# A change to a kernel

A Trainium2 kernel in Tile. Each change is traced through the code before it is run; then its result is given, and at the end why.

## The inputs

From the reference program:

~~~python
D_MODEL = 1024
BATCH = 1
SEQ = 256
DEPTH = 1
D_MIX = D_MODEL
D_A = D_MIX // 2
D_B = D_MIX - D_A
N_HEADS_A = 8
HEAD_DIM_A = D_A // N_HEADS_A
N_GROUPS_B = 8
GROUP_DIM_B = D_B // N_GROUPS_B
CHUNK = 128
CONV_WIDTH = 31
D_IN = 2 * D_A + 2 * D_B
D_FF = -(-8 * D_MODEL // (3 * 256)) * 256
N_MOD = 6
EPS = 1e-6
CHUNK_2 = 64
MIX_WIDTH = D_MODEL
POOL_WIDTH = MIX_WIDTH // 2
POOL_WINDOWS = (2, 4, 8, 16)
POOL_GROUP = POOL_WIDTH // len(POOL_WINDOWS)
ATTN_HEADS = 8
HEAD_DIM = (MIX_WIDTH - POOL_WIDTH) // ATTN_HEADS
ATTN_WIDTH = ATTN_HEADS * HEAD_DIM
IDX_HEADS = 8
IDX_DIM = 64
TOPK_MAX = 256
Q_BLOCK = 128
ROPE_THETA = 10000.0
MEM_TOKENS = 256
MEM_HEADS = 4
MEM_HEAD_DIM = 128
MEM_WIDTH = MEM_HEADS * MEM_HEAD_DIM
N_GROUPS = 4
EXPERTS_PER_GROUP = 8
EXPERT_FF = 256
TOP_K_EXPERTS = 2
OFF_POOL = 0
OFF_Q = OFF_POOL + POOL_WIDTH
OFF_K = OFF_Q + ATTN_WIDTH
OFF_V = OFF_K + ATTN_WIDTH
OFF_QI = OFF_V + ATTN_WIDTH
OFF_KI = OFF_QI + IDX_HEADS * IDX_DIM
def setup_inputs(seed=0):
    out = dict(first_inputs(seed))
    for name, value in second_inputs(seed + 1).items():
        if name != "x":
            out[name + "_2"] = value
    return out
def setup_inputs(seed=0):
    import zlib
    import numpy as np
    out = dict(_drawn_inputs(seed))
    spreads = {}
    factors = {'a_ln_g': 3.538,
     'a_ln_b': 6.143,
     'b_conv_b': 2.86,
     'b_gn_b': 3.435,
     'mix_norm_2': 3.475,
     'pool_scale_2': 3.772,
     'q_norm_2': 8.0,
     'k_norm_2': 8.0,
     'idx_k_norm_2': 3.271,
     'xattn_norm_2': 8.0,
     'mem_norm_2': 8.0,
     'xattn_q_norm_2': 8.0,
     'xattn_k_norm_2': 8.0,
     'ffn_norm_2': 3.016,
     'router_group_b_2': 3.31,
     'router_expert_b_2': 6.293}
    for name, (base, spread) in spreads.items():
        noise = np.random.default_rng([zlib.crc32(name.encode()), seed]).standard_normal(out[name].shape)
        drawn = base * np.exp(spread * noise) if base else spread * noise
        out[name] = __import__('jax').numpy.asarray(drawn.astype(out[name].dtype))
    for name, factor in factors.items():
        out[name] = (out[name] * factor).astype(out[name].dtype)
    return out
~~~

## The kernel

This version passes the check below. Parts that the changes do not touch are left out, as marked.

~~~python
import numpy as np
import concourse.bass as bass
import concourse.tile as tile
from concourse import mybir
F32 = mybir.dt.float32
F32R = mybir.dt.float32r
I32 = mybir.dt.int32
U32 = mybir.dt.uint32
AF = mybir.ActivationFunctionType
ALU = mybir.AluOpType
AX = mybir.AxisListType
T, D, DA, DF = 256, 1024, 512, 2816
KT = D // 128
# ... lines 14 to 18 left out
VEC = [
    ("c", 8), ("norm1_g", 8), ("b_u", 4), ("b_val", 4), ("b_gate", 4), ("taps", 4 * TAPS),
    ("conv_b", 4), ("gn_g", 4), ("gn_b", 4), ("on_a", 4), ("on_b", 4), ("norm2_g", 8),
    ("ada_b", 48), ("adaf_b", 16), ("norm_f_g", 8), ("mix_norm", 8), ("pool_scale", 4),
    ("q_norm", 1), ("k_norm", 1), ("ik_norm", 1), ("xn", 8), ("mn", 8), ("xq_norm", 1),
    ("xk_norm", 1), ("fn", 8),
# ... lines 25 to 69 left out
def layout(v):
# ... lines 71 to 84 left out
    vec = {
        "c": cols(g["c"]), "norm1_g": cols(g["norm1_g"]), "b_u": cols(b_in[0:512]),
# ... lines 87 to 94 left out
        "xn": cols(g["xattn_norm_2"]), "mn": cols(g["mem_norm_2"]),
        "xq_norm": cols(g["xattn_q_norm_2"]), "xk_norm": cols(g["xattn_k_norm_2"]),
# ... lines 97 to 110 left out
    for name, arg in PLAN:
# ... lines 112 to 118 left out
        elif name == "in_gv":
# ... lines 120 to 142 left out
        elif name == "mk":
            full(rowk(wkv[:, 0:512]))
        elif name == "mv":
# ... lines 146 to 169 left out
    out = {
        "xt": fm(g["x"][0]), "mt": fm(g["mem_2"][0]), "cv": cv, "cst": constants(), "cosin": rope_tables(),
        "stream": stream,
        "wr": wr.reshape(KT, 128, 40).transpose(1, 0, 2), "br": br,
# ... lines 174 to 176 left out
def plan():
    p = [("mk", 0), ("mv", 0)] + [("ada", i) for i in range(4)]
    p += [("in_gv", 0), ("in_gv", 1), ("misc", 0), ("in_v", 0), ("in_u", 0)]
# ... lines 180 to 195 left out
RAW = ("mk", "mv")
SPLIT = ("in_gv", "in_v", "in_u", "mk", "mv", "out", "fin", "fout", "in2", "in2v", "out2", "wq", "wo")
# ... lines 198 to 202 left out
CONV_PE = (3,)
# ... lines 204 to 215 left out
class View:
# ... lines 217 to 225 left out
    def unsqueeze(self, d):
        return self._step(np.expand_dims(self.arr, d), "unsqueeze", (d,), {})
# ... lines 228 to 231 left out
    def rearrange(self, pattern, **sizes):
        left, right = ([t.split() for t in s.replace("(", " ( ").replace(")", " ) ").split("\n")]
                       for s in pattern.split("->"))
# ... lines 235 to 287 left out
def cost(eng, name, args, kw):
# ... lines 289 to 294 left out
    if eng == "tensor":
        mv = kw["in_"] if name == "transpose" else kw["rhs"]
        n = 128 if name == "transpose" else mv.free()
        fast = any(s[0] == "bitcast" for s in mv.steps)
# ... lines 299 to 301 left out
    if eng == "scalar":
        c = (0.05 if src.buf.pool == "B" else 0.094) + n / 1.2e3
        c += 0.093 * sum(isinstance(kw.get(k), View) for k in ("scale", "bias", "accum_out"))
# ... lines 305 to 317 left out
class Recorder:
    READS = ("in_", "in0", "in1", "lhsT", "rhs", "identity", "scalar", "scalar1", "scalar2",
             "scale", "bias", "in_max", "in_values", "in_to_replace")
# ... lines 321 to 365 left out
    def access(self, op, view, write):
        b = view.buf
# ... lines 368 to 375 left out
        e = view.extent()
        if b.pool == "B":
            e = (0, 128, 0, 512)
        full = write and (b.pool == "B" or view.free() == e[3] - e[2])
# ... lines 380 to 396 left out
    def plan(self, prio):
# ... lines 398 to 402 left out
        since, freed, users, holder, after = {}, {}, {}, {}, []
# ... lines 404 to 435 left out
        while len(order) < n:
# ... lines 437 to 460 left out
            for b in op.new:
                if b not in place:
                    free = slots[b.pool]
                    k = place[b] = min((s, i) for i, s in enumerate(free) if s is not None)[1]
# ... lines 465 to 590 left out
def _build(tc, a, out, dbg, ctx):
# ... lines 592 to 601 left out
    V, S, G, PE, SY = (Engine(rec, e) for e in ("vector", "scalar", "gpsimd", "tensor", "sync"))
    buf = rec.buf
    def view(reg, lo, *dims, dt=F32):
        return rec.part(reg, lo, *dims, dt=dt)
    def Reg():
        return buf("R", CHW)
    def fixed(n, name, dt=F32, constant=True):
        return rec.fixed(const.tile([128, n], dt, name=name), n, constant)
    def small(*dims):
        return buf("s", *dims)
    def show(name, ap):
        if dbg is not None and name in dbg:
            SY.dma_start(out=dbg[name], in_=ap)
# ... lines 615 to 619 left out
    def ahead(name, arg, part=0, parts=1):
        if part == 0:
            loads[name, arg] = Reg()
        n = size(name, arg)
        o, lo, hi = offs[name, arg], n * part // parts, n * (part + 1) // parts
        SY.dma_start(out=loads[name, arg][:, lo:hi],
                     in_=a["stream"][o:o + 128 * n].rearrange("(p n) -> p n", p=128)[:, lo:hi])
    def take(name, arg, parts=1):
        if (name, arg) not in loads:
            for i in range(parts):
                ahead(name, arg, i, parts)
        return loads.pop((name, arg))
    rx = Reg()
    xt = view(rx, 0, KT, T)
    km = view(rx, 2048, 4, T)
    vm = view(rx, 3072, 2, 512)
    mt = view(rx, 2048, KT, T)
    cv, cst = fixed(NV, "cv"), fixed(NC_, "cst")
    SY.dma_start(out=cv, in_=a["cv"])
    SY.dma_start(out=cst[:, 0:132], in_=a["cst"][:, 0:132])
    SY.dma_start(out=xt, in_=a["xt"])
    for pool, n in (("P", 2048), ("P", 2048), ("T", T)):
        rec.host(pool, Reg(), n)
    small_pool = ["T"]
    def col(name, j=0):
        o = VOFF[name] + j
        return cv[:, o:o + 1]
# ... lines 647 to 652 left out
    inv_d = fixed(1, "inv_d")
    G.memset(inv_d, 1.0 / D)
    inv_a = fixed(1, "inv_a")
    G.memset(inv_a, 1.0 / DA)
    inv_h = fixed(1, "inv_h")
    G.memset(inv_h, 1.0 / 128)
# ... lines 659 to 661 left out
    for p in PLAN:
# ... lines 663 to 669 left out
        elif p[0] == "in_gv":
            if p[1]:
                order += [(("in_gv", i), 2 * m + k) for m in range(2) for i in range(2)
# ... lines 673 to 676 left out
    def piece(name):
        p, k = order.pop(next(i for i, (p, _) in enumerate(order) if p[0] == name))
# ... lines 679 to 684 left out
        S.activation(out=b[:, 0], in_=src, func=AF.Copy)
        V.tensor_tensor(out=b[:, 1], in0=src, in1=b[:, 0], op=ALU.subtract)
        return b[:, 0], b[:, 1]
    def bank():
        return buf("B", 512)
# ... lines 690 to 694 left out
    def mm(ps, ls, rs, start, stop):
        for i in range(len(ls)):
            for j in range(len(rs) - i):
                last = i == len(ls) - 1
                PE.matmul(out=ps, lhsT=ls[i], rhs=rs[j], start=start and i + j == 0,
# ... lines 700 to 702 left out
    def dense(name, act_):
        w = piece(name)
        ps = bank()[:, 0:T]
        for k in range(KT):
            mm(ps, at(w, slice(None), slice(128 * k, 128 * k + 128)), at(act_, slice(None), k),
               k == 0, k == KT - 1)
        return ps
    def dense4(name, act_, pieces=range(4), ps=None):
        if not ps:
            two = [bank(), bank()]
            ps = [b[:, T * i:T * i + T] for b in two for i in range(2)]
        for i in pieces:
            w = piece(name)
            for kk in range(2):
                k = 2 * i + kk
                for n in range(4):
                    c = slice(512 * kk + 128 * n, 512 * kk + 128 * n + 128)
                    mm(ps[n], at(w, slice(None), c), at(act_, slice(None), k),
                       k == 0 and n % 2 == 0, k == KT - 1)
        return ps
    def moving(name, act_):
        ps = [bank(), bank()]
        for i in range(4):
            w = piece(name)
            for kk in range(2):
                k = 2 * i + kk
                c = slice(512 * kk, 512 * kk + 512)
                for t in range(2):
                    mm(ps[t], at(act_, slice(None), k, slice(128 * t, 128 * t + 128)),
                       at(w, slice(None), c), k == 0, k == KT - 1)
        return ps
# ... lines 734 to 744 left out
    def pair(reg, kt=KT, lo=0):
        return (view(reg, lo, kt, T, dt=F32R), view(reg, lo + kt * T, kt, T, dt=F32R))
    def split(dst, k, src, scale=None, bias=None):
        ah, al = dst
        if scale is not None:
            S.activation(out=ah[:, k], in_=src, func=AF.Copy, scale=scale)
            V.scalar_tensor_tensor(out=al[:, k], in0=src, scalar=scale, in1=ah[:, k],
                                   op0=ALU.mult, op1=ALU.subtract)
        elif bias is not None:
            S.activation(out=ah[:, k], in_=src, func=AF.Identity, bias=bias)
            V.scalar_tensor_tensor(out=al[:, k], in0=src, scalar=bias, in1=ah[:, k],
                                   op0=ALU.add, op1=ALU.subtract)
        else:
            S.activation(out=ah[:, k], in_=src, func=AF.Copy)
            V.tensor_tensor(out=al[:, k], in0=src, in1=ah[:, k], op=ALU.subtract)
    def small3(n, nm, dt=F32):
        return Recorder.shaped(fixed(2 * n, nm, dt, False), (2, n))
    def ta(nm="ta"):
        return buf(small_pool[0], T)
    def tb(nm="tb"):
        return buf(small_pool[0], T)
    class Sums:
        def __init__(self):
            self.acc, self.n = [], 0
        def add(self, src):
            i = self.n % 2
            self.n += 1
            if self.n <= 2:
                self.acc.append(buf(small_pool[0], T))
            acc = self.acc[i]
            if self.n <= 2:
                S.activation(out=acc, in_=src, func=AF.Square)
                return
            q = buf(small_pool[0], T)
            S.activation(out=q, in_=src, func=AF.Square)
            (G, V)[i].tensor_tensor(out=acc, in0=acc, in1=q, op=ALU.add)
    def rstd(out_, in_):
        S.activation(out=out_, in_=in_, func=AF.Sqrt, bias=eps[0:in_.shape[0], 0:1])
        V.reciprocal(out=out_, in_=out_)
    def square(r):
        r2 = small(2)
        V.tensor_tensor(out=r2, in0=r, in1=r, op=ALU.mult)
        return r2
    def rstd_by(out_, in_, r, r2):
        shape = [128, 2, in_.shape[2]]
        V.tensor_tensor(out=out_, in0=in_, in1=r2[:].unsqueeze(2).to_broadcast(shape), op=ALU.mult)
        rstd(out_, out_)
        V.tensor_tensor(out=out_, in0=out_, in1=r[:].unsqueeze(2).to_broadcast(shape), op=ALU.mult)
    def norm_col(accs, inv):
        ps = bank()
        for t in range(2):
            for i, acc in enumerate(accs):
                PE.matmul(out=ps[:, t:t + 1], lhsT=acc[:, 128 * t:128 * t + 128], rhs=inv,
                          start=(i == 0), stop=(i == len(accs) - 1))
        r = small(2)
        rstd(r, ps[:, 0:2])
        return r
    def norm_bc(r):
        dg = buf(small_pool[0], 2, 128)
        ps = bank()
        for t in range(2):
            V.tensor_scalar(out=dg[:, t], in0=ident, scalar1=r[:, t:t + 1], scalar2=None,
                            op0=ALU.mult)
            PE.matmul(out=ps[:, 128 * t:128 * t + 128], lhsT=ones, rhs=dg[:, t], start=True,
                      stop=True)
        return ps[:, 0:T]
    def head_cols(sqs, by=None):
        n = len(sqs)
        ps = bank()
        p3 = ps[:, 0:4 * n].rearrange("p (t g) -> p t g", t=2)
        for t in range(2):
            for j in range(n):
                PE.matmul(out=p3[:, t, 2 * j:2 * j + 2], lhsT=sqs[j][:, 128 * t:128 * t + 128],
                          rhs=cs("half"), start=True, stop=True)
        r = small(2, 2 * n)
        if by:
            rstd_by(r, p3, *by)
# ... lines 822 to 824 left out
    def head_rows(r):
        ps = bank()
        rt = tb("rt")[0:8]
        for t in range(2):
            PE.transpose(out=ps[0:8, 128 * t:128 * t + 128], in_=r[:, t, 0:8], identity=ident)
        S.activation(out=rt, in_=ps[0:8, 0:T], func=AF.Copy)
        return rt
    def head_bc(rt, j):
        ps = bank()[:, 0:T]
        PE.matmul(out=ps, lhsT=cs("sel", 128 * j, 128 * j + 128, rows=8), rhs=rt, start=True,
                  stop=True)
        return ps
    ca = fixed(KT, "ca")
    S.activation(out=ca, in_=cv[:, VOFF["c"]:VOFF["c"] + 8], func=AF.Silu)
    cond = fixed(64, "cond")
    r1 = Reg()
    caw = view(r1, 3192, KT, 35)
    G.memset(caw, 0.0)
    V.tensor_copy(out=caw[:, :, 3], in_=ca)
    def ada_cols(c, n, step, s, sums):
        p2 = bank()
        for b in range(4):
            PE.matmul(out=p2[:, 4 * b:4 * b + n], lhsT=s[:, 128 * b:128 * b + 128], rhs=sums,
                      start=True, stop=True)
        o = VOFF["ada_b"]
        to, by = (v.rearrange("p (i b) -> p i b", b=4)[:, c:c + step * (n - 1) + 1:step]
                  for v in (cond, cv[:, o:o + 64]))
        V.tensor_tensor(out=to, in0=p2[:, 0:16].rearrange("p (b i) -> p i b", b=4)[:, 0:n],
                        in1=by, op=ALU.add)
    def ada_pe(chunks, then=None):
        s = buf("U", 512)
        ps = bank()
        for i, c in enumerate(chunks):
            w = view(take("ada", c), 0, KT, 512)
            for k in range(KT):
                j = k % 4
                PE.matmul(out=ps[32 * j:32 * j + 32], lhsT=caw[:, k, 3 - i:35 - i], rhs=w[:, k],
                          start=(i == 0 and k < 4), stop=(c == chunks[-1] and k >= 4),
                          tile_position=(0, 32 * j), skip_group_check=True)
            if then:
                then(i)
        S.activation(out=s, in_=ps, func=AF.Copy)
        ada_cols(chunks[0], len(chunks), chunks[-1] - chunks[-2], s, cs("e4", 0, len(chunks)))
    def ada_v(name, i):
        reg = take(name, i)
        w = view(reg, 0, KT, 512)
        s = buf("U", 512)
        for k in range(KT):
            if k == 0:
                V.tensor_scalar(out=s, in0=w[:, 0], scalar1=ca[:, 0:1], scalar2=None, op0=ALU.mult)
            else:
                V.scalar_tensor_tensor(out=s, in0=w[:, k], scalar=ca[:, k:k + 1], in1=s,
                                       op0=ALU.mult, op1=ALU.add)
        ada_cols(i + (12 if name == "adaf" else 0), 1, 1, s, ones[:, 0:1])
    def cd(i, k):
        return cond[:, 8 * i + k:8 * i + k + 1]
    def gain(name, i, tag, k=0, n=KT):
        t, o = fixed(n, tag), VOFF[name] + k
        V.scalar_tensor_tensor(out=t, in0=cond[:, 8 * i + k:8 * i + k + n], scalar=1.0,
                               in1=cv[:, o:o + n], op0=ALU.add, op1=ALU.mult)
        return t
    def modulated(dst, src, g, rbc, i):
        for k in range(KT):
            t = ta()
            V.scalar_tensor_tensor(out=t, in0=src[:, k], scalar=g[:, k:k + 1], in1=rbc,
                                   op0=ALU.mult, op1=ALU.mult)
            split(dst, k, t, bias=cd(i, k))
    def normed(dst, k0, src, n, g, rbc):
        for j in range(n):
            t = ta()
# ... lines 895 to 900 stand in the diff
        V.tensor_tensor(out=d, in0=ident.unsqueeze(1).to_broadcast([128, TAPS, 128]),
                        in1=cv[:, o:o + TAPS].unsqueeze(2).to_broadcast([128, TAPS, 128]),
                        op=ALU.mult)
        return d
    sums = Sums()
    for k in range(KT):
        sums.add(xt[:, k])
    rb = buf(small_pool[0], T)
# ... lines 909 to 933 stand in the diff
            PE.matmul(out=ps, lhsT=diag[j][:, i], rhs=ypad[:, j, i:i + T], start=(i == 0),
                      stop=(i == TAPS - 1))
        S.activation(out=yc[:, j], in_=ps, func=AF.Identity, bias=col("conv_b", j))
    def conv(js):
        for i in range(TAPS):
            for j in js:
                o = VOFF["taps"] + j * TAPS + i
                w, src = cv[:, o:o + 1], ypad[:, j, i:i + T]
                if j == 0:
                    if i == 0:
                        S.activation(out=yc[:, j], in_=src, func=AF.Identity, scale=w,
                                     bias=col("conv_b", j))
                    else:
                        q = buf(small_pool[0], T)
                        S.activation(out=q, in_=src, func=AF.Copy, scale=w)
                        G.tensor_tensor(out=yc[:, j], in0=yc[:, j], in1=q, op=ALU.add)
                elif i == 0:
                    V.tensor_scalar(out=yc[:, j], in0=src, scalar1=w, scalar2=col("conv_b", j),
                                    op0=ALU.mult, op1=ALU.add)
                else:
                    V.scalar_tensor_tensor(out=yc[:, j], in0=src, scalar=w, in1=yc[:, j],
                                           op0=ALU.mult, op1=ALU.add)
    def glu(ps, j, sg):
        V.scalar_tensor_tensor(out=ypad[:, j, TAPS - 1:], in0=ps, scalar=col("b_val", j), in1=sg,
                               op0=ALU.add, op1=ALU.mult)
    def gate(ps, j):
        t = tb("sg")
        S.activation(out=t, in_=ps, func=AF.Sigmoid, bias=col("b_gate", j))
        return t
    gv = [[], []]
    for m in range(2):
        for i in range(2):
            gv[i] = dense4("in_gv", h, range(2 * m, 2 * m + 2), gv[i])
# ... lines 967 to 970 left out
    SY.dma_start(out=cst[:, 132:], in_=a["cst"][:, 132:])
    r2 = take("misc", 0)
    rows, sp, bsb = view(r2, 0, 3, 512), view(r2, 1536, 8, 128), view(r2, 2560, 4, 128)
    ya = view(r2, 3072, 4, T)
    G.affine_select(out=sp, in_=sp, pattern=[[0, 8], [1, 128]], compare_op=ALU.is_ge, fill=0.0,
                    base=0, channel_multiplier=-1)
    def v_norm(ps):
        for t in range(2):
            V.tensor_tensor(out=vt[:, t], in0=ps[t], in1=rows[:, 0], op=ALU.add)
        for t in range(2):
            S.activation(out=vt[:, t], in_=vt[:, t], func=AF.Gelu)
        mv = small(2, 2)
        for t in range(2):
            s6 = small(6)
            V.bn_stats(out=s6, in_=vt[:, t])
            V.bn_aggr(out=mv[:, t], in_=s6)
        rv = small(2)
        S.activation(out=rv, in_=mv[:, :, 1], func=AF.Sqrt, bias=eps[:, 0:1])
        V.reciprocal(out=rv, in_=rv)
        for t in range(2):
            V.tensor_scalar(out=vt[:, t], in0=vt[:, t], scalar1=mv[:, t, 0:1],
# ... lines 992 to 994 left out
        for t in range(2):
            V.tensor_tensor(out=vt[:, t], in0=vt[:, t], in1=rows[:, 2], op=ALU.add)
    v_norm(moving("in_v", h))
    for j in range(4):
        ps = dense("in_u", h)
        S.activation(out=ya[:, j], in_=ps, func=AF.Gelu, bias=col("b_u", j))
    suma = Sums()
    y = pair(Reg())
    def mix():
        for j in range(4):
            p2 = bank()
            for t in range(2):
                for e in range(2):
                    hh = 2 * j + e
                    PE.matmul(out=p2[64 * e:64 * e + 64, 128 * t:128 * t + 128],
                              lhsT=vt[:, t, 64 * hh:64 * hh + 64], rhs=sp[:, hh], start=True,
                              stop=True, skip_group_check=True)
            mb = ta("mb")
            V.tensor_tensor(out=mb.rearrange("p (t s) -> p t s", t=2),
                            in0=p2[:, 0:T].rearrange("p (t s) -> p t s", t=2),
                            in1=bsb[:, j].unsqueeze(1).to_broadcast([128, 2, 128]), op=ALU.add)
            V.tensor_tensor(out=ya[:, j], in0=mb, in1=ya[:, j], op=ALU.mult)
            suma.add(ya[:, j])
        show("ya", ya)
        bc = norm_bc(norm_col(suma.acc, inv_a))
        normed(y, 0, ya, 4, "on_a", bc)
    mix()
    sumb = Sums()
    def gn():
        sq4 = view(r1, 0, 4, T)
        for j in range(4):
            ps = bank()[:, 0:T]
            PE.matmul(out=ps, lhsT=cs("blk"), rhs=yc[:, j], start=True, stop=True)
            V.tensor_tensor(out=yc[:, j], in0=yc[:, j], in1=ps, op=ALU.subtract)
            S.activation(out=sq4[:, j], in_=yc[:, j], func=AF.Square)
        r = head_cols([sq4[:, j] for j in range(4)])
        rt = head_rows(r)
        for j in range(4):
            bc = head_bc(rt, j)
            V.scalar_tensor_tensor(out=yc[:, j], in0=yc[:, j], scalar=col("gn_g", j), in1=bc,
                                   op0=ALU.mult, op1=ALU.mult)
            S.activation(out=yc[:, j], in_=yc[:, j], func=AF.Silu, bias=col("gn_b", j))
            sumb.add(yc[:, j])
        show("yb", yc)
        normed(y, 4, yc, 4, "on_b", norm_bc(norm_col(sumb.acc, inv_a)))
# ... lines 1040 to 1044 left out
    ada_pe((4, 5))
    def residual(gate):
        sq = Sums()
        def fin(n):
            if gate is None:
                V.tensor_tensor(out=xt[:, n], in0=ac[n], in1=xt[:, n], op=ALU.add)
            else:
                V.scalar_tensor_tensor(out=xt[:, n], in0=ac[n], scalar=cd(gate, n),
                                       in1=xt[:, n], op0=ALU.mult, op1=ALU.add)
            sq.add(xt[:, n])
        return sq, fin
# ... lines 1056 to 1058 left out
    rbc = norm_bc(norm_col(sq2.acc, inv_d))
    rb = buf(small_pool[0], T)
    S.activation(out=rb, in_=rbc, func=AF.Copy)
    ada_pe(range(6, 10))
    g2 = gain("norm2_g", 4, "g2")
    h = pair(Reg())
    modulated(h, xt, g2, rb, 3)
    rhid = Reg()
# ... lines 1067 to 1069 left out
    hids = [(view(rhid, 2048 * i, 2, T, dt=F32R), view(rhid, 2048 * i + 512, 2, T, dt=F32R))
            for i in range(2)]
    def hidden(j, ps):
        for i in range(2):
            sg = tb("sg")
            S.activation(out=sg, in_=ps[i], func=AF.Silu)
            V.tensor_tensor(out=sg, in0=ps[2 + i], in1=sg, op=ALU.mult)
            split(hids[j % 2], i, sg)
    for j in range(NF):
        ps = dense4("fin", h)
# ... lines 1080 to 1086 left out
    gf = gain("norm_f_g", 7, "gf")
    rbf = norm_bc(norm_col(sqf.acc, inv_d))
    rb = buf(small_pool[0], T)
    S.activation(out=rb, in_=rbf, func=AF.Copy)
    sqx = Sums()
    h = pair(Reg())
    for k in range(KT):
        t = ta()
        V.scalar_tensor_tensor(out=t, in0=xt[:, k], scalar=gf[:, k:k + 1], in1=rb, op0=ALU.mult,
                               op1=ALU.mult)
        S.activation(out=xt[:, k], in_=t, func=AF.Identity, bias=cd(6, k))
        split(h, k, xt[:, k], scale=col("mix_norm", k))
        sqx.add(xt[:, k])
    show("xf", xt)
    ri_ = Reg()
    zk, kd, ki = (view(ri_, 256 * i, T) for i in range(3))
    zq, qi = view(ri_, 768, 4, T), view(ri_, 1792, 4, T)
    NK = (128, 256)
    score = [view(ri_, 2816, 128), view(ri_, 2944, 256)]
    cosin = view(ri_, 3200, 2, T)
    SY.dma_start(out=cosin, in_=a["cosin"].rearrange("p (a n) -> p a n", a=2))
    rqk = Reg()
    qn, kn, vt = view(rqk, 0, 4, T), view(rqk, 1024, 4, T), view(rqk, 2048, 2, 512)
    sq4 = view(rqk, 3072, 4, T)
    rb = buf(small_pool[0], T)
    rmx = norm_col(sqx.acc, inv_d)
    rmx = (rmx, square(rmx))
    S.activation(out=rb, in_=norm_bc(rmx[0]), func=AF.Copy)
    def rope(dst, src):
        ps = bank()[:, 0:T]
        PE.matmul(out=ps, lhsT=cs("perm"), rhs=src, start=True, stop=True)
        t = ta("rp")
        G.tensor_tensor(out=dst, in0=src, in1=cosin[:, 0], op=ALU.mult)
        V.tensor_tensor(out=t, in0=ps, in1=cosin[:, 1], op=ALU.mult)
        V.tensor_tensor(out=dst, in0=dst, in1=t, op=ALU.add)
    def unscaled(ps, dst):
        V.tensor_tensor(out=dst, in0=ps, in1=rb, op=ALU.mult)
    wi = small(2, 8)
    def key_index():
        q = tb("sq")
        S.activation(out=q, in_=zk, func=AF.Square)
        pd = bank()[:, 0:T]
        PE.matmul(out=pd, lhsT=cs("dup"), rhs=zk, start=True, stop=True)
        S.activation(out=kd, in_=pd, func=AF.Copy, scale=col("ik_norm"))
        ps = bank()
        for t in range(2):
            PE.matmul(out=ps[:, 8 * t:8 * t + 8], lhsT=zk[:, 128 * t:128 * t + 128],
                      rhs=cs("ident", 64, 72), start=True, stop=True)
        V.scalar_tensor_tensor(out=wi, in0=ps[:, 0:16].rearrange("p (t h) -> p t h", t=2),
                               scalar=(64.0 ** -0.5) * (8.0 ** -0.5),
                               in1=rmx[1][:].unsqueeze(2).to_broadcast([128, 2, 8]), op0=ALU.mult,
                               op1=ALU.mult)
        hc = head_cols([q], rmx)
        V.tensor_tensor(out=kd, in0=kd, in1=norm_bc(hc[:, :, 0]), op=ALU.mult)
        rope(ki, kd)
    def query_index():
# ... lines 1143 to 1146 left out
        for j in range(4):
            for t in range(2):
                two = [bank(), bank()]
                for e in range(2):
                    PE.matmul(out=two[e][:, 0:NK[t]],
                              lhsT=qi[64 * e:64 * e + 64, j, 128 * t:128 * t + 128],
                              rhs=ki[64 * e:64 * e + 64, 0:NK[t]], start=True, stop=True)
                for e in range(2):
                    hh = 2 * j + e
                    rl = ta("rl")[:, 0:NK[t]]
                    S.activation(out=rl, in_=two[e][:, 0:NK[t]], func=AF.Relu)
                    if hh == 0:
                        V.tensor_scalar(out=score[t], in0=rl, scalar1=wi[:, t, 0:1], scalar2=None,
                                        op0=ALU.mult)
                    else:
                        V.scalar_tensor_tensor(out=score[t], in0=rl, scalar=wi[:, t, hh:hh + 1],
                                               in1=score[t], op0=ALU.mult, op1=ALU.add)
        for t in range(2):
            n = NK[t]
            V.memset(score[t][0:64, n - 64:n], LOW)
        show("score", score[1])
        for i in range(8):
            for t in range(2):
                b8 = small(8)
                V.max(out=b8, in_=score[t])
                V.match_replace(out=score[t], in_to_replace=b8, in_values=score[t], imm_value=MARK)
        for t in range(2):
            V.tensor_scalar(out=score[t], in0=score[t], scalar1=MARK, scalar2=NEG,
                            op0=ALU.not_equal, op1=ALU.mult)
    ps = dense4("in2", h)
    S.activation(out=zk, in_=ps[0], func=AF.Copy)
    for j in range(3):
        S.activation(out=zq[:, j], in_=ps[1 + j], func=AF.Copy)
    key_index()
    S.activation(out=zq[:, 3], in_=dense("in2", h), func=AF.Copy)
    query_index()
    def heads(dst, j, ps, g):
        z = tb("z")
        S.activation(out=z, in_=ps, func=AF.Copy, scale=col(g))
        S.activation(out=sq4[:, j], in_=ps, func=AF.Square)
        rope(dst[:, j], z)
    for j in range(4):
# ... lines 1189 to 1196 stand in the diff
        rk = head_cols([sq4[:, j] for j in range(4)], rmx)
        rt = head_rows(rk)
# ... lines 1199 to 1229 stand in the diff
    pw = view(lgb, 2048, 4, 128)
    SY.dma_start(out=pw, in_=a["pw"])
    lg = [view(lga, 0, 8, 128), view(lga, 1024, 8, 256)]
    pt = [view(lga, 3072, 8, 128), view(lgb, 0, 8, 256)]
    def pool(j, ps):
        u = tb("u")
        unscaled(ps, u)
        win = 2 << j
        cur, step = u, 1
        while step < win:
            nx = ta("pl")
            S.activation(out=nx[:, 0:step], in_=cur[:, 0:step], func=AF.Copy)
            V.tensor_tensor(out=nx[:, step:T], in0=cur[:, step:T], in1=cur[:, 0:T - step],
                            op=ALU.add)
            cur, step = nx, 2 * step
        mx = tb("mx")
        V.scalar_tensor_tensor(out=mx[:, 16:T], in0=cur[:, 16:T], scalar=1.0 / win,
                               in1=u[:, 16:T], op0=ALU.mult, op1=ALU.subtract)
        V.tensor_tensor(out=mx[:, 0:16], in0=cur[:, 0:16], in1=cs("rec", 16 * j, 16 * j + 16),
                        op=ALU.mult)
        V.tensor_tensor(out=mx[:, 0:16], in0=mx[:, 0:16], in1=u[:, 0:16], op=ALU.subtract)
        p2 = bank()[:, 0:T]
        PE.matmul(out=p2, lhsT=pw[:, j], rhs=mx, start=True, stop=True)
        yp = ta("yp")
        S.activation(out=yp, in_=p2, func=AF.Copy, scale=col("pool_scale", j))
        split(y, j, yp)
    def attend():
        for j in range(4):
            for t in range(2):
                n = NK[t]
                two = [bank(), bank()]
                for e in range(2):
                    PE.matmul(out=two[e][:, 0:n],
                              lhsT=qn[64 * e:64 * e + 64, j, 128 * t:128 * t + 128],
                              rhs=kn[64 * e:64 * e + 64, j, 0:n], start=True, stop=True)
                for e in range(2):
                    hh = 2 * j + e
                    V.scalar_tensor_tensor(out=lg[t][:, hh], in0=two[e][:, 0:n],
                                           scalar=rq[:, t, hh:hh + 1], in1=score[t],
                                           op0=ALU.mult, op1=ALU.add)
        sums = []
        for t in range(2):
            mxn = small(8)
            V.reduce_max(out=mxn, in_=lg[t], axis=AX.X)
            V.tensor_scalar(out=mxn, in0=mxn, scalar1=-1.0, scalar2=None, op0=ALU.mult)
            sume = small(8)
            sums.append(sume)
# ... lines 1277 to 1279 left out
        return sums
    def attended(sums):
        for t in range(2):
            V.reciprocal(out=sums[t], in_=sums[t])
            for i in range(0, 8, 4):
                V.tensor_tensor(out=lg[t][:, i:i + 4], in0=lg[t][:, i:i + 4],
                                in1=sums[t][:, i:i + 4].unsqueeze(2).to_broadcast(
                                    [128, 4, NK[t]]), op=ALU.mult)
            for hh in range(8):
                ps = bank()
                for s in range(t + 1):
                    PE.transpose(out=ps[:, 128 * s:128 * s + 128],
                                 in_=lg[t][:, hh, 128 * s:128 * s + 128], identity=ident)
                (S.copy if hh % 2 else V.tensor_copy)(out=pt[t][:, hh], in_=ps[:, 0:NK[t]])
        for j in range(4):
            ps = bank()[:, 0:T]
            for t in range(2):
                for s in range(t + 1):
                    for e in range(2):
                        hh = 2 * j + e
                        PE.matmul(out=ps[64 * e:64 * e + 64, 128 * t:128 * t + 128],
                                  lhsT=vt[:, s, 64 * hh:64 * hh + 64],
                                  rhs=pt[t][:, hh, 128 * s:128 * s + 128],
                                  start=(s == 0), stop=(s == t), skip_group_check=True)
            split(y, 4 + j, ps)
    key_norm()
    sums = attend()
    for j in range(4):
        pool(j, dense("in2", h))
    ps = moving("in2v", h)
    for t in range(2):
        S.activation(out=vt[:, t], in_=ps[t], func=AF.Copy, scale=rmx[0][:, t:t + 1])
    rd1 = Reg()
    wr, br = view(rd1, 3072, KT, 40), view(rd1, 3072 + KT * 40, 40)
    SY.dma_start(out=wr, in_=a["wr"])
    SY.dma_start(out=br, in_=a["br"])
# ... lines 1316 to 1322 stand in the diff
    accum("out2", ac, y, range(4), first=True)
    accum("out2", ac, y, range(4, 8), last=True, fin=fin)
    show("x3", xt)
    rh, rc2 = Reg(), Reg()
    h = pair(rh)
    om = buf("P", 2, 4, T, dt=F32R)
    om = (om[:, 0], om[:, 1])
    rec.host("W", rc2[:, 2048:4096], T)
    small_pool[0] = "W"
    qm, pm = view(rd1, 0, 4, T), view(rd1, 1024, 4, 2, T)
    lm = [view(rc2, 1024 * t, 4, T) for t in range(2)]
    for k in range(KT):
        split(h, k, xt[:, k], scale=col("xn", k))
    rx_ = norm_col(sq4_.acc, inv_d)
    ps = dense4("wq", h)
    pr = bank()
    for j in range(4):
        S.activation(out=qm[:, j], in_=ps[j], func=AF.Copy, scale=col("xq_norm"))
        q = tb("sq")
        S.activation(out=q, in_=ps[j], func=AF.Square)
        for t in range(2):
            PE.matmul(out=pr[:, 4 * t + j:4 * t + j + 1], lhsT=q[:, 128 * t:128 * t + 128],
                      rhs=inv_h, start=True, stop=True)
    rmq = small(2, 4)
    rstd_by(rmq, pr[:, 0:8].rearrange("p (t j) -> p t j", t=2), rx_, square(rx_))
    V.tensor_scalar(out=rmq, in0=rmq, scalar1=128.0 ** -0.5, scalar2=None, op0=ALU.mult)
    units = [(i, t) for i in range(2) for t in range(2)]
    sume = small(2, 4)
    for i, t in units:
        ps = bank()
        for jj in range(2):
            j = 2 * i + jj
            PE.matmul(out=ps[:, T * jj:T * jj + T], lhsT=qm[:, j, 128 * t:128 * t + 128],
                      rhs=km[:, j], start=True, stop=True)
        mxn = small(2)
        V.reduce_max(out=mxn, in_=ps.rearrange("p (j m) -> p j m", j=2), axis=AX.X)
        V.scalar_tensor_tensor(out=mxn, in0=mxn, scalar=-1.0, in1=rmq[:, t, 2 * i:2 * i + 2],
                               op0=ALU.mult, op1=ALU.mult)
        for jj in range(2):
            j = 2 * i + jj
            S.activation(out=lm[t][:, j], in_=ps[:, T * jj:T * jj + T], func=AF.Exp,
                         bias=mxn[:, jj:jj + 1], scale=rmq[:, t, j:j + 1],
                         accum_out=sume[:, t, j:j + 1])
    for i, t in units:
        V.reciprocal(out=sume[:, t, 2 * i:2 * i + 2], in_=sume[:, t, 2 * i:2 * i + 2])
        V.tensor_tensor(out=lm[t][:, 2 * i:2 * i + 2], in0=lm[t][:, 2 * i:2 * i + 2],
                        in1=sume[:, t, 2 * i:2 * i + 2].unsqueeze(2).to_broadcast([128, 2, T]),
                        op=ALU.mult)
        for jj in range(2):
            j = 2 * i + jj
            ps = bank()
            for s in range(2):
                PE.transpose(out=ps[:, 128 * s:128 * s + 128],
# ... lines 1376 to 1379 left out
        if t == 1:
            for j in (2 * i, 2 * i + 1):
                ps = bank()[:, 0:T]
                for s in range(2):
                    PE.matmul(out=ps, lhsT=vm[:, s, 128 * j:128 * j + 128], rhs=pm[:, j, s],
                              start=(s == 0), stop=(s == 1))
                split(om, j, ps)
# ... lines 1387 to 1390 left out
    ht = view(rx, 2048, 2, D)
    rf = norm_col(sq5.acc, inv_d)
    pl = bank()
    lgt = small3(40, "lgt")
    for t in range(2):
        for k in range(KT):
            PE.matmul(out=pl[:, 64 * t:64 * t + 40], lhsT=xt[:, k, 128 * t:128 * t + 128],
                      rhs=wr[:, k], start=(k == 0), stop=(k == KT - 1))
    for t in range(2):
        V.scalar_tensor_tensor(out=lgt[:, t], in0=pl[:, 64 * t:64 * t + 40],
                               scalar=rf[:, t:t + 1], in1=br, op0=ALU.mult, op1=ALU.add)
    for t in range(2):
        for i in range(2):
            ps = bank()
            for kk in range(4):
                PE.transpose(out=ps[:, 128 * kk:128 * kk + 128],
                             in_=xt[:, 4 * i + kk, 128 * t:128 * t + 128], identity=ident)
            S.activation(out=ht[:, t, 512 * i:512 * i + 512], in_=ps, func=AF.Copy,
                         scale=rf[:, t:t + 1])
# ... lines 1410 to 1418 left out
    def iota(n):
        return cs("iota", 0, n).unsqueeze(1).to_broadcast([128, 2, n])
    for t in range(2):
        V.max(out=m8[:, t], in_=lgt[:, t, 0:8])
    for t in range(2):
        V.max_index(out=i8[:, t], in_max=m8[:, t], in_values=lgt[:, t, 0:8])
    V.tensor_copy(out=gi[:, :, 0:1], in_=i8[:, :, 0:1])
    V.tensor_tensor(out=g4, in0=iota(4), in1=over(gi[:, :, 0:1], 4), op=ALU.is_equal)
    V.tensor_tensor(out=eg, in0=lgt[:, :, 8:40].rearrange("p t (g e) -> p t g e", g=4),
                    in1=g4[:].unsqueeze(3).to_broadcast([128, 2, 4, 8]), op=ALU.mult)
    V.tensor_reduce(out=ei, in_=eg.rearrange("p t g e -> p t e g"), axis=AX.X, op=ALU.add)
    for t in range(2):
        V.max(out=e8[:, t], in_=ei[:, t])
    for t in range(2):
        V.max_index(out=j8[:, t], in_max=e8[:, t], in_values=ei[:, t])
    V.tensor_copy(out=gi[:, :, 1:3], in_=j8[:, :, 0:2])
    V.scalar_tensor_tensor(out=gi[:, :, 1:3], in0=over(gi[:, :, 0:1], 2), scalar=8.0,
                           in1=gi[:, :, 1:3], op0=ALU.mult, op1=ALU.add)
    V.tensor_tensor(out=am, in0=iota(32), in1=over(gi[:, :, 1:2], 32), op=ALU.is_equal)
    V.tensor_tensor(out=a2, in0=iota(32), in1=over(gi[:, :, 2:3], 32), op=ALU.is_equal)
    V.tensor_tensor(out=asum, in0=am, in1=a2, op=ALU.add)
    pp, pc = bank(), bank()
    PE.matmul(out=pp[:, 0:32], lhsT=cs("triu"), rhs=asum[:, 0], start=True, stop=True)
    PE.matmul(out=pp[:, 32:64], lhsT=ones, rhs=asum[:, 0], start=True, stop=False)
    PE.matmul(out=pp[:, 32:64], lhsT=cs("triu"), rhs=asum[:, 1], start=False, stop=True)
    V.tensor_scalar(out=far, in0=asum, scalar1=-4096.0, scalar2=4096.0, op0=ALU.mult, op1=ALU.add)
    V.tensor_tensor(out=pos, in0=far, in1=pp[:, 0:64].rearrange("p (t e) -> p t e", t=2),
                    op=ALU.add)
    slot_ = fixed(32, "slot", constant=False)
    V.tensor_copy(out=slot_, in_=cs("iota"))
    def places(q):
        s8 = buf("U", 2, 8, CAP)
        for t in range(2):
            V.tensor_tensor(out=s8[:, t], in0=slot_[:].unsqueeze(1).to_broadcast([128, 8, CAP]),
                            in1=pos[:, t, 4 * q:4 * q + 8].unsqueeze(2).to_broadcast(
# ... lines 1454 to 1456 left out
    V.tensor_scalar(out=ng[:, :, 0:1], in0=m8[:, :, 0:1], scalar1=-1.0, scalar2=None, op0=ALU.mult)
    V.tensor_tensor(out=ng[:, :, 2:3], in0=e8[:, :, 1:2], in1=e8[:, :, 0:1], op=ALU.subtract)
    for t in range(2):
        S.activation(out=ex[:, t], in_=lgt[:, t, 0:4], func=AF.Exp, bias=ng[:, t, 0:1],
                     accum_out=ng[:, t, 1:2])
    S.activation(out=ng[:, :, 2:3], in_=ng[:, :, 2:3], func=AF.Exp)
    V.tensor_scalar(out=ng[:, :, 3:4], in0=ng[:, :, 2:3], scalar1=1.0, scalar2=None, op0=ALU.add)
    V.tensor_tensor(out=ng[:, :, 3:4], in0=ng[:, :, 3:4], in1=ng[:, :, 1:2], op=ALU.mult)
    V.reciprocal(out=pw_[:, :, 0:1], in_=ng[:, :, 3:4])
    V.tensor_tensor(out=pw_[:, :, 1:2], in0=pw_[:, :, 0:1], in1=ng[:, :, 2:3], op=ALU.mult)
    V.tensor_tensor(out=wt, in0=am, in1=over(pw_[:, :, 0:1], 32), op=ALU.mult)
    V.tensor_tensor(out=a2, in0=a2, in1=over(pw_[:, :, 1:2], 32), op=ALU.mult)
    V.tensor_tensor(out=wt, in0=wt, in1=a2, op=ALU.add)
    PE.matmul(out=pc[:, 0:32], lhsT=ones, rhs=asum[:, 0], start=True, stop=False)
    PE.matmul(out=pc[:, 0:32], lhsT=ones, rhs=asum[:, 1], start=False, stop=True)
    mc = small(1)
    V.reduce_max(out=mc, in_=pc[:, 0:32], axis=AX.X)
    rd = small(8)
    rs_ = small(1)
    V.tensor_scalar(out=rd, in0=cs("thr"), scalar1=mc[:, 0:1], scalar2=None, op0=ALU.is_lt)
    V.tensor_reduce(out=rs_, in_=rd, axis=AX.X, op=ALU.add)
    nr = fixed(1, "nr", I32, False)
    V.tensor_copy(out=nr, in_=rs_)
    show("wt", wt)
    show("pos", pos)
    def gather(xg, s8):
        for k in range(KT):
            ps = bank()[:, 0:T]
            for t in range(2):
                PE.matmul(out=ps, lhsT=ht[:, t, 128 * k:128 * k + 128],
                          rhs=s8[:, t].rearrange("p e c -> p (e c)"), start=(t == 0),
                          stop=(t == 1))
            if k % 2:
                S.activation(out=xg[:, k], in_=ps, func=AF.Copy, scale=col("fn", k))
            else:
                V.tensor_scalar(out=xg[:, k], in0=ps, scalar1=col("fn", k), scalar2=None,
                                op0=ALU.mult)
    def combine(q, ye, sw, ac, ns=range(8)):
        for n in ns:
            PE.matmul(out=ac[n], lhsT=ye[:, 128 * n:128 * n + 128], rhs=sw,
                      start=(q == 0 and n % 2 == 0), stop=(q == 7), skip_group_check=True)
    def experts(reg_, ac, s8):
        last = None
        xg, ye = view(reg_, 0, KT, T), view(reg_, 2048, D)
        hid, sw, hT = (view(reg_, 3072 + T * i, T) for i in range(3))
        for q in range(8):
            if q % 2 == 0:
# ... lines 1504 to 1507 left out
                for t in range(2):
                    V.tensor_tensor(out=w8[:, t], in0=s8[:, t],
                                    in1=wt[:, t, 4 * q:4 * q + 8].unsqueeze(2).to_broadcast(
                                        [128, 8, CAP]), op=ALU.mult)
                s8 = None
            pg = bank()
            for s in range(4):
                reg = take("gu", (q, s))
                w = view(reg, 0, 4, 2, 512)
                for kk in range(2):
                    k = 2 * s + kk
                    for e in range(4):
                        o_ = 128 * (q % 2) + 32 * e
                        PE.matmul(out=pg[32 * e:32 * e + 32], lhsT=xg[:, k, o_:o_ + 32],
                                  rhs=w[:, e, kk], start=(k == 0), stop=(k == KT - 1),
# ... lines 1523 to 1527 left out
            ps = bank()
            for t in range(2):
                PE.transpose(out=ps[:, 128 * t:128 * t + 128],
# ... lines 1531 to 1533 left out
            ps = bank()
            for f in range(2):
                PE.transpose(out=ps[:, 128 * f:128 * f + 128], in_=hid[:, 128 * f:128 * f + 128],
                             identity=ident)
            V.tensor_copy(out=hT, in_=ps[:, 0:256])
            pd = [bank(), bank()]
            if q == 7:
                break
            for f in range(2):
                reg = take("dn", (q, f))
                w = view(reg, 0, 4, D)
                for i in range(2):
                    for e in range(4):
                        PE.matmul(out=pd[i][32 * e:32 * e + 32],
# ... lines 1548 to 1554 left out
        for i in range(2):
            w = view(regs[i], 0, 2, 2, 4, T)
            for m in range(2):
                for f in range(2):
                    for e in range(4):
                        PE.matmul(out=pd[i][32 * e:32 * e + 32, T * m:T * m + T],
# ... lines 1561 to 1567 left out
                V.tensor_tensor(out=xt[:, n:n + 2], in0=ac.b[n // 2], in1=xt[:, n:n + 2],
                                op=ALU.add)
                SY.dma_start(out=out[:, n:n + 2], in_=xt[:, n:n + 2])
# ... lines 1571 to 1575 left out
    with tc.For_i(1, rounds, 1):
        V.tensor_scalar(out=slot_, in0=slot_, scalar1=float(CAP), scalar2=None, op0=ALU.add)
        experts(Reg(), Accum(), None)
        rec.flush()
def kernel(**inputs):
# ... lines 1581 to 1588 left out
    out = nc.dram_tensor("out_0_dram", (128, KT, T), F32, kind="ExternalOutput").ap()
# ... lines 1590 to 1594 left out
~~~

## The check

Each version is built for the chip and then run in the instruction-level simulator with its race detector on. The run must end, and the outputs must be finite and agree with the reference within bounds. A version can fail by a data race, a semaphore race, a deadlock, NaN or inf, wrong values, a read of memory that it has not written, or a refusal by the build. The simulator fills memory that was never written with NaN and refuses most reads of bytes that still belong to an earlier tile. Tile gives a tile its slot at its first write; tiles of one tag take their slots in the order in which the code first writes them, while other ready work may be reordered; a deadlock over slots is found when the kernel is built. The race detector takes semaphore waits and drains, with what follows from them, as order. Queue order serves between TensorE's matmuls and transposes, except in the row-tile case below; on another engine it does not order a compute instruction's write after an earlier compute instruction's read, whatever the distance. It also counts as data races, when nothing orders them, two engines on one PSUM bank and 32-partition quadrant, reads included; two matmuls from different row tiles of one tiling mode into one bank and quadrant; and two Pool instructions in which different Q7 cores both read or both write the same 16 partitions, the cores being counted from each operand's start partition. A wait on an engine's compute instruction covers its earlier compute instructions. Most reads of SBUF or PSUM bytes last written under another tensor's name are refused, padding included.

## Change 1, to the kernel above

~~~diff
--- before.py
+++ after.py
@@ -895,6 +895,31 @@
             V.scalar_tensor_tensor(out=t, in0=src[:, j], scalar=col(g, j), in1=rbc, op0=ALU.mult,
                                    op1=ALU.mult)
             split(dst, k0 + j, t)
+    def memory():
+        hm = (view(Reg(), 0, KT, T),)
+        for k in range(KT):
+            S.activation(out=hm[0][:, k], in_=mt[:, k], func=AF.Copy, scale=col("mn", k))
+        sums = Sums()
+        for k in range(KT):
+            sums.add(mt[:, k])
+        rmem = norm_col(sums.acc, inv_d)
+        rmem2 = square(rmem)
+        def k_norm_mem(j, ps):
+            q = tb("sq")
+            S.activation(out=q, in_=ps, func=AF.Square)
+            S.activation(out=km[:, j], in_=ps, func=AF.Copy, scale=col("xk_norm"))
+            p2 = bank()
+            for t in range(2):
+                PE.matmul(out=p2[:, t:t + 1], lhsT=q[:, 128 * t:128 * t + 128], rhs=inv_h, start=True,
+                          stop=True)
+            rk = small(2, 1)
+            rstd_by(rk, p2[:, 0:2].unsqueeze(2), rmem, rmem2)
+            V.tensor_tensor(out=km[:, j], in0=km[:, j], in1=norm_bc(rk[:, :, 0]), op=ALU.mult)
+        for j, ps in enumerate(dense4("mk", hm)):
+            k_norm_mem(j, ps)
+        ps = moving("mv", hm)
+        for t in range(2):
+            S.activation(out=vm[:, t], in_=ps[t], func=AF.Copy, scale=rmem[:, t:t + 1])
     def diagonal(j):
         d = Reg()[:, 0:128 * TAPS].rearrange("p (i n) -> p i n", i=TAPS)
         o = VOFF["taps"] + j * TAPS
@@ -909,25 +934,30 @@
     S.activation(out=rb, in_=norm_bc(norm_col(sums.acc, inv_d)), func=AF.Copy)
     rxr = Reg()
     xr = view(rxr, 0, KT, T)
-    diag = {j: diagonal(j) for j in CONV_PE}
     for k in range(KT):
         V.tensor_tensor(out=xr[:, k], in0=xt[:, k], in1=rb, op=ALU.mult)
     h = pair(Reg())
-    for i in range(2):
-        ada_pe((i, i + 2))
-        if i == 0:
-            ahead("in_gv", 0)
-            ahead("in_gv", 1)
-        g1 = gain("norm1_g", 1, f"g1_{i}", 4 * i, 4)
-        for k in range(4 * i, 4 * i + 4):
-            t = ta()
-            V.tensor_scalar(out=t, in0=xr[:, k], scalar1=g1[:, k - 4 * i:k - 4 * i + 1],
-                            scalar2=cd(0, k), op0=ALU.mult, op1=ALU.add)
-            split(h, k, t)
+    ada_pe((0, 2))
+    g1 = gain("norm1_g", 1, "g1_0", 0, 4)
+    for k in range(0, 4):
+        t = ta()
+        V.tensor_scalar(out=t, in0=xr[:, k], scalar1=g1[:, k - 0:k - 0 + 1],
+                        scalar2=cd(0, k), op0=ALU.mult, op1=ALU.add)
+        split(h, k, t)
+    ahead("in_gv", 0)
+    ada_pe((1, 3))
+    g1 = gain("norm1_g", 1, "g1_1", 4, 4)
+    for k in range(4, 8):
+        t = ta()
+        V.tensor_scalar(out=t, in0=xr[:, k], scalar1=g1[:, k - 4:k - 4 + 1],
+                        scalar2=cd(0, k), op0=ALU.mult, op1=ALU.add)
+        split(h, k, t)
+    ahead("in_gv", 1)
     ypad = view(r1, 0, 4, TAPS - 1 + T)
     yc = view(r1, 1144, 4, T)
     vt = view(r1, 2168, 2, 512)
     G.memset(ypad[:, :, 0:TAPS - 1], 0.0)
+    diag = {j: diagonal(j) for j in CONV_PE}
     def conv_pe(j):
         ps = bank()[:, 0:T]
         for i in range(TAPS):
@@ -1189,8 +1219,6 @@
         heads(qn, j, dense("in2", h), "q_norm")
     rq = head_cols([sq4[:, j] for j in range(4)], rmx)
     V.tensor_scalar(out=rq, in0=rq, scalar1=64.0 ** -0.5, scalar2=None, op0=ALU.mult)
-    SY.dma_start(out=mt, in_=a["mt"])
-    ahead("mk", 0)
     for j in range(4):
         heads(kn, j, dense("in2", h), "k_norm")
     def key_norm():
@@ -1199,31 +1227,6 @@
         for j in range(4):
             V.tensor_tensor(out=kn[:, j], in0=kn[:, j], in1=head_bc(rt, j), op=ALU.mult)
         show("kn", kn)
-    def memory():
-        hm = (view(Reg(), 0, KT, T),)
-        for k in range(KT):
-            S.activation(out=hm[0][:, k], in_=mt[:, k], func=AF.Copy, scale=col("mn", k))
-        sums = Sums()
-        for k in range(KT):
-            sums.add(mt[:, k])
-        rmem = norm_col(sums.acc, inv_d)
-        rmem2 = square(rmem)
-        def k_norm_mem(j, ps):
-            q = tb("sq")
-            S.activation(out=q, in_=ps, func=AF.Square)
-            S.activation(out=km[:, j], in_=ps, func=AF.Copy, scale=col("xk_norm"))
-            p2 = bank()
-            for t in range(2):
-                PE.matmul(out=p2[:, t:t + 1], lhsT=q[:, 128 * t:128 * t + 128], rhs=inv_h, start=True,
-                          stop=True)
-            rk = small(2, 1)
-            rstd_by(rk, p2[:, 0:2].unsqueeze(2), rmem, rmem2)
-            V.tensor_tensor(out=km[:, j], in0=km[:, j], in1=norm_bc(rk[:, :, 0]), op=ALU.mult)
-        for j, ps in enumerate(dense4("mk", hm)):
-            k_norm_mem(j, ps)
-        ps = moving("mv", hm)
-        for t in range(2):
-            S.activation(out=vm[:, t], in_=ps[t], func=AF.Copy, scale=rmem[:, t:t + 1])
     ry = Reg()
     y = pair(ry)
     lga, lgb = Reg(), Reg()
@@ -1316,7 +1319,6 @@
     for k in range(KT):
         V.tensor_scalar(out=wr[:, k], in0=wr[:, k], scalar1=col("fn", k), scalar2=None,
                         op0=ALU.mult)
-    memory()
     attended(sums)
     ac = Accum()
     sq4_, fin = residual(None)
~~~

### Trace

1. Hunks in order.
 - Hunk 1 adds `def memory():` after `normed`. It names `Reg()` (pool R), `mt`, `km`, `vm`, the weights "mk" and "mv", banks from `bank()`, and small tiles.
 - Hunk 2 moves `diag` from before the `xr` loop to after the `ypad` memset. It unrolls the two trips of `for i in range(2)`. It also moves `ahead("in_gv", 0)` behind the first four `split` calls and `ahead("in_gv", 1)` behind the last four.
 - Hunk 3 deletes `SY.dma_start(out=mt, in_=a["mt"])` and `ahead("mk", 0)`.
 - Hunk 4 deletes the old `def memory():`.
 - Hunk 5 deletes the call `memory()` before `attended(sums)`.

2. Hunk 1, body. Is the moved text the same as the old? `hm`, `sums`, `rmem`, `rmem2`, `k_norm_mem`, the "mk" loop and the "mv" loop match line for line. The names it closes over (`mt`, `km`, `vm`, `inv_d`, `inv_h`, `norm_col`, `norm_bc`, `square`, `dense4`, `moving`) are all bound above it. A `def` by itself emits no instruction, so this hunk alone alters nothing on the chip.

3. Hunk 2, the unrolled loop. For i=0 the old code ran `ada_pe((0, 2))`, then `gain("norm1_g", 1, "g1_0", 0, 4)`, then k = 0..3 with column `k - 0`. The new lines give the same values. At k=3 the column is `g1[:, 3:4]` of a 4-wide tile, in bounds. For i=1 the old code ran `ada_pe((1, 3))`, tag "g1_1", start 4. At k=4 the column is 0, at k=7 it is 3, also in bounds. `cd(0, k)` reads cond columns 0..7.

4. Who writes those cond columns? `ada_cols(0, 2, 2, ...)` has c=0, n=2, step=2, so it writes chunks 0 and 2, which are cond columns 0..3 and 8..11 when column = 4*chunk + b. `cd(0, k)` for k<4 reads 0..3, and `gain` with i=1, k=0 reads 8..11. The second call writes 4..7 and 12..15, read by k = 4..7 and `gain(..., 4, 4)`. Each read has its writer ahead of it. Closed.

5. Hunk 2, the loads. `ahead` stores a Reg in `loads["in_gv", 0]` and in `loads["in_gv", 1]`. The first `dense4("in_gv", h, ...)` comes after both, at `gv[i] = dense4(...)`, so the order of the two DMAs does not leave a piece unloaded. The two take separate Regs, each written before `piece` reads it.

6. Hunk 2, `diag`. Its destination is a fresh `Reg()`, written by one Vector multiply from `ident` and `cv`. Its readers are the matmuls in `conv_pe`, defined below it. The dict is bound before any call of `conv_pe`, because the function itself is defined later. Can the later allocation starve pool R? At this point live Regs are `rx`, three hosts, `r1`, the `h` pair, up to two in_gv loads, then `diag`. The old code held `diag` through both `ada_pe` calls, while the new one takes it after them, so the count held during those calls falls by one. The pool size is in lines left out, so no total can be formed. The demand printed does not rise.

7. Hunks 3 and 5. Does anything still load `mt` or call `memory`? The old call stood between the `wr` scaling loop and `attended(sums)`, and its line is gone. The `+` lines hold no `memory()` and no DMA from `a["mt"]`. Could an untouched, unprinted top-level line call it? Before the old definition such a line would have met an unbound local in the passing code. After it, it would have run the memory path a second time beside the deleted call. No printed line gives such a call.

8. What did the removed code produce? `km = view(rx, 2048, 4, T)` covers rx columns 2048..3071 and `vm = view(rx, 3072, 2, 512)` covers 3072..4095. `mt = view(rx, 2048, KT, T)` covers 2048..4095, the same columns. Printed writers of rx columns 2048 and up were:
 - the `mt` DMA, deleted;
 - `S.activation(out=km[:, j], ...)` and the following multiply, inside `memory`;
 - `S.activation(out=vm[:, t], ...)`, inside `memory`;
 - `ht = view(rx, 2048, 2, D)`, written after the cross attention.
 `xt = view(rx, 0, KT, T)` fills only 0..2047.

9. Who reads them? In the `units` loop, first trip i=0, t=0, jj=0: `PE.matmul(out=ps[:, 0:256], lhsT=qm[:, 0, 0:128], rhs=km[:, 0], ...)` reads rx columns 2048..2303. The middle trip i=1, t=0, jj=0 reads `km[:, 2]`, columns 2560..2815. The last, i=1, t=1, jj=1, reads `km[:, 3]`, columns 2816..3071. Later `PE.matmul(out=ps, lhsT=vm[:, s, 128 * j:128 * j + 128], rhs=pm[:, j, s], ...)` reads 3072..4095. None of these has a producer in the new version.

10. Could `ht` supply the bytes? Its first write is `S.activation(out=ht[:, t, ...], scale=rf[:, t:t + 1])`, where `rf = norm_col(sq5.acc, inv_d)` is traced after those reads. The transposes that feed it take `xt` at that later point in the code. So the bytes come too late and hold another quantity.

11. What lies in those bytes at the read? `rx` is the first `Reg()`, its first write is the early `xt` DMA, and it is still in use at the end, so nothing else shares its slot while it lives. With the first slot fresh, the columns were never written and hold the NaN fill. Had an earlier tile used the slot, they would be another tile's bytes and the read would be refused. Both cases are a read with no writer under `rx`.

12. Could the effect be masked? The scores go through `V.reduce_max`, then `AF.Exp`, into `lm`, `pm` and `om`, then onward to `xt` and the output. No mask or select removes them, so the result would not be finite even if the read were let through.

13. Other remains. The plan entries ("mk", 0) and ("mv", 0) stay in `PLAN`, and `piece` selects by name, so other names still find their pieces. Whether unconsumed pieces are objected to lies in lines left out. Removing `memory()` also removes its R slot, its banks and small tiles, which adds no new wait cycle in printed code.

14. Weighing. Hunk 2 closes: same values, each read with its writer. The removed call and load do not close. On every schedule the first cross-attention matmul reads `km[:, 0]`, which nothing in this version writes. The forecast is a failure by a read of unwritten memory. NaN in the scores is the next consequence, should the read itself be allowed.

Verdict before the run: it reads memory that it has not written, or goes out of bounds (chance of passing: 3 in 100).

### Result

The version read memory that it had not written, or went out of bounds.

~~~text
RuntimeError: Attempt to read data for sbuf tensor R1_0_132 (id: 62) accessed memory that's uninitialized
~~~

## Why change 1 failed

Another version passed the same check. Against the failing version:

~~~diff
--- before.py
+++ after.py
@@ -927,6 +927,9 @@
                         in1=cv[:, o:o + TAPS].unsqueeze(2).to_broadcast([128, TAPS, 128]),
                         op=ALU.mult)
         return d
+    SY.dma_start(out=mt, in_=a["mt"])
+    ahead("mk", 0)
+    ahead("mv", 0)
     sums = Sums()
     for k in range(KT):
         sums.add(xt[:, k])
@@ -937,6 +940,7 @@
     for k in range(KT):
         V.tensor_tensor(out=xr[:, k], in0=xt[:, k], in1=rb, op=ALU.mult)
     h = pair(Reg())
+    memory()
     ada_pe((0, 2))
     g1 = gain("norm1_g", 1, "g1_0", 0, 4)
     for k in range(0, 4):
~~~

Change 1 moved `def memory():` earlier and deleted three working lines: `SY.dma_start(out=mt, in_=a["mt"])`, `ahead("mk", 0)` and the call `memory()`. Nothing printed calls it any more. `memory` was the writer of `km = view(rx, 2048, 4, T)` and `vm = view(rx, 3072, 2, 512)`, and the deleted DMA filled `mt` over the same columns 2048 to 4095 of `rx`. The writes of `rx` left before cross attention go through `xt`, such as `SY.dma_start(out=xt, in_=a["xt"])`, columns 0 to 2047. Cross attention still runs `PE.matmul` with `rhs=km[:, j]`; its first trip reads columns 2048 to 2303, before any write to `ht`. The message calls an SBUF tensor `R1_0_132` uninitialized. That this is `rx` and that `km` is the read are likely; the message names no instruction.

The rule, most reads need an earlier write of those bytes under the same tensor's name, is the check's, and the message applies it. The repair restores the `mt` load, `ahead("mk", 0)` and the call `memory()`, all at an earlier place, and adds `ahead("mv", 0)`, which is not among the deleted lines. That cures the missing computation and does not merely silence the check. A chip would be harmed too (not run): the code leaves whatever SBUF held there to serve as memory keys and values, so the output would be wrong.

The trace in hindsight. Steps 7 to 9 decided it: no call, no writer, and a surviving reader of `km`. The cause is the real one.

Step 6 is false where it says "the count held during those calls falls by one". In the first `ada_pe` only `diag` is gone, one Reg. In the second the old code held `diag` and both in_gv loads, while the new code holds only `ahead("in_gv", 0)`, so the count falls by two. The conclusion that demand does not rise there stands.

Step 12, "No mask or select removes them", rests partly on left-out lines between `split(om, j, ps)` and `ht`. Step 7 leans on left-out lines for a hidden call; the result and the repair settle that doubt. Step 11 left open whether the bytes were unwritten or another tile's; the message says uninitialized.

To carry over. When a change moves a function's definition, check that its call and the loads feeding it moved too, and for each deleted writer find every remaining reader of those columns.
